# A change to a kernel

A Trainium2 kernel in raw Bass. Each change is traced through the code before it is run; then its result is given, and at the end why.

## The inputs

From the reference program:

~~~python
D_MODEL = 1024
BATCH = 1
SEQ = 256
DEPTH = 2
GRID_W = 64
CTX_LEN = 256
Q_BLOCK = 128
EPS = 1e-6
ROPE_BASE = 10000.0
N_MOD = 6
SC_WIDTH = D_MODEL // 2
SC_IN = 3 * SC_WIDTH
SC_KERNEL = 3
MLA_V = 128
MLA_NOPE = 128
MLA_ROPE = 64
MLA_HEADS = (D_MODEL - SC_WIDTH) // MLA_V
MLA_Q_RANK = 3 * D_MODEL // 8
MLA_KV_RANK = D_MODEL // 4
EVEN_IN = SC_IN + MLA_Q_RANK + MLA_KV_RANK + MLA_ROPE
MLA_SCALE = (MLA_NOPE + MLA_ROPE) ** -0.5
DIFF_WIDTH = 3 * D_MODEL // 4
DIFF_HEAD = 64
DIFF_HEADS = DIFF_WIDTH // (2 * DIFF_HEAD)
DIFF_SCALE = DIFF_HEAD ** -0.5
FNET_WIDTH = D_MODEL - DIFF_WIDTH
FNET_GROUPS = 4
FNET_GROUP_DIM = FNET_WIDTH // FNET_GROUPS
ODD_IN = 3 * DIFF_WIDTH + FNET_WIDTH
D_FF = ((8 * D_MODEL // 3 + 127) // 128) * 128
N_EXPERTS = 8
TOP_K = 2
kernel_name = 'hybrid_diffusion_conv_mla_diffattn_fnet_moe'
_drawn_inputs = setup_inputs
def setup_inputs(seed: int = 0) -> dict:
    key = jax.random.key(seed)
    ks = iter(list(jax.random.split(key, 32)))
    ne, no = (DEPTH + 1) // 2, DEPTH // 2
    D, F, E = D_MODEL, D_FF, N_EXPERTS
    def nrm(shape, std):
        return std * jax.random.normal(next(ks), shape, jnp.float32)
    def gain(shape):
        return 1.0 + nrm(shape, 0.02)
    return {
        'x': nrm((BATCH, SEQ, D), 1.0),
        'c': nrm((BATCH, D), 1.0),
        'ctx': nrm((BATCH, CTX_LEN, D), 1.0),
        'c_ctx': nrm((D,), 1.0),
        'ev_mod_w': nrm((ne, D, N_MOD * D), 0.5 * D ** -0.5),
        'ev_mod_b': nrm((ne, N_MOD * D), 0.02),
        'ev_norm_g': gain((ne, 4, D)),
        'ev_w_in': nrm((ne, D, EVEN_IN), D ** -0.5),
        'ev_conv_w': nrm((ne, SC_KERNEL, SC_WIDTH), SC_KERNEL ** -0.5),
        'ev_q_norm_g': gain((ne, MLA_Q_RANK)),
        'ev_w_uq': nrm((ne, MLA_Q_RANK, MLA_HEADS * (MLA_NOPE + MLA_ROPE)), MLA_Q_RANK ** -0.5),
        'ev_kv_norm_g': gain((ne, MLA_KV_RANK)),
        'ev_w_ukv': nrm((ne, MLA_KV_RANK, MLA_HEADS * (MLA_NOPE + MLA_V)), MLA_KV_RANK ** -0.5),
        'ev_w_out': nrm((ne, D, D), D ** -0.5),
        'ev_ffn_gate': nrm((ne, D, F), D ** -0.5),
        'ev_ffn_up': nrm((ne, D, F), D ** -0.5),
        'ev_ffn_down': nrm((ne, F, D), F ** -0.5),
        'od_mod_w': nrm((no, D, N_MOD * D), 0.5 * D ** -0.5),
        'od_mod_b': nrm((no, N_MOD * D), 0.02),
        'od_norm_g': gain((no, 4, D)),
        'od_w_in': nrm((no, D, ODD_IN), D ** -0.5),
        'od_lambda': nrm((no, 4, DIFF_HEAD), 0.1),
        'od_subln_g': gain((no, 2 * DIFF_HEAD)),
        'od_w_out': nrm((no, D, D), D ** -0.5),
        'od_router': nrm((no, D, E), D ** -0.5),
        'od_exp_gate': nrm((no, E, D, F), D ** -0.5),
        'od_exp_up': nrm((no, E, D, F), D ** -0.5),
        'od_exp_down': nrm((no, E, F, D), F ** -0.5),
    }
def setup_inputs(seed=0):
    import zlib
    import numpy as np
    out = dict(_drawn_inputs(seed))
    spreads = {}
    factors = {'ev_q_norm_g': 4.879, 'ev_kv_norm_g': 7.227, 'od_subln_g': 4.159}
    for name, (base, spread) in spreads.items():
        noise = np.random.default_rng([zlib.crc32(name.encode()), seed]).standard_normal(out[name].shape)
        drawn = base * np.exp(spread * noise) if base else spread * noise
        out[name] = __import__('jax').numpy.asarray(drawn.astype(out[name].dtype))
    for name, factor in factors.items():
        out[name] = (out[name] * factor).astype(out[name].dtype)
    return out
~~~

## The kernel

This version passes the check below. Parts that the changes do not touch are left out, as marked.

~~~python
import math
from contextlib import ExitStack
import concourse.bass as bass
import numpy as np
from concourse import mybir
ALU = mybir.AluOpType
ACT = mybir.ActivationFunctionType
AX = mybir.AxisListType
F32 = mybir.dt.float32
F32R = mybir.dt.float32r
I32 = mybir.dt.int32
P = 128
D = 1024
KD = D // P
TL = 256
T = 512
FF = 2816
NF = FF // P
NE = 8
EPS = 1e-6
HEADS = 4
QR, KVR = 3, 2
MLA_SCALE = (128 + 64) ** -0.5
# ... lines 24 to 27 left out
PIECE = 2048
# ... lines 29 to 32 left out
PER_EXPERT = 33
AHEAD = 3
MOD_LAYER0 = 24
JOINT = 4
M_WOUT, M_GU, M_DOWN, M_OIN, M_OOUT, MAIN = 9, 13, 35, 46, 56, 60
MOE_STREAM = 2 + NE * PER_EXPERT + AHEAD
EARLY_SLOTS = 3
OIN_COLUMNS = (0, 1, 2, 9, 3, 4, 5, 6, 7, 8)
SLOTS = 11
SPLITS = 3
# ... lines 43 to 64 left out
RING_AT = {e: p for p, e in enumerate(RING)}
VEC = {}
_at = 0
for _n, _w in (("cond", 16), ("mod_b0", 96), ("mod_b1", 96), ("norm0", 64), ("norm1", 64), ("conv", 12),
               ("qn", QR), ("kvn", KVR), ("subln", 1), ("lam", 4), ("router", 64)):
# ... lines 70 to 80 stand in the diff
OUT_UNITS = [(0, 0), (0, 1), (1, 0), (2, 0), (3, 0), (1, 1), (2, 1), (3, 1)]
GU_UNITS = [(m, h) for h in range(2) for m in range(3)]
# ... lines 83 to 96 stand in the diff
    return slice(*NORM_COLS.get(n, ALL))
def halves_of(n):
    lo, hi = NORM_COLS.get(n, ALL)
    return range(lo // TL, hi // TL)
# ... lines 101 to 104 left out
def rinv_free(n):
    lo, hi = NORM_COLS.get(n, ALL)
    older = [p for p in ROOTS[:ROOT_AT[n]] if NORM_COLS.get(p, ALL)[0] < hi and lo < NORM_COLS.get(p, ALL)[1]]
    return max([0] + [i + 1 for e, i in T_AT.items() if e[0] in older])
# ... lines 109 to 117 left out
def evac_banks(e):
# ... lines 119 to 121 left out
    pair = 2 * ((i + (kind in ("i", "t"))) % 2)
# ... lines 123 to 128 left out
    for kind, first, count in (("w", 0, WIN), ("g", M_GU, NF), ("i", M_OIN, 10), ("t", M_OOUT, 4)):
# ... lines 130 to 148 left out
def build(nc, x_d, vec_d, cst_d, rope_d, dft_d, uq_d, ukv_d, w_d, out_d):
    sent = nc.dram_tensor("sent", (NE * SLOTS_OF, D), F32).ap()
    back = nc.dram_tensor("back", (NE * SLOTS_OF, D), F32).ap()
    with ExitStack() as ctx:
# ... lines 153 to 155 left out
        def sem(name):
            if name not in sems:
                sems[name] = ctx.enter_context(nc.semaphore(name))
            return sems[name]
        ps = ctx.enter_context(nc.psum_tensor("ps", [P, 8, 512], F32))
# ... lines 161 to 169 left out
        ident, ones, tri, iota, rot = (cst[:, i, :] for i in range(5))
        rope = sb("rope", [P, 2, TL])
        vec = sb("vec", [P, NVEC])
        mod0 = sb("mod0", [P, 48, 2])
        mod1 = sb("mod1", [P, 48, 2])
        scl = sb("scl", [P, 2, 4, KD, 2])
        rinv = sb("rinv", [P, T])
        sq = sb("sq", [P, 2, T])
        t2 = sb("t2", [P, T])
        small = sb("small", [P, 96])
        eps = small[:, 92:93]
# ... lines 181 to 183 left out
        def area(at, *dims):
            n = int(np.prod(dims))
            v = raw[:, H0 + at:H0 + at + n]
            if len(dims) == 2:
                v = v.rearrange("p (a b) -> p a b", a=dims[0])
            if len(dims) == 3:
                v = v.rearrange("p (a b c) -> p a b c", a=dims[0], b=dims[1])
            return v
        t3 = area(15872 + 2 * (JOINT - 1), T)
        tmp = [t2[:, :], t3]
# ... lines 194 to 213 left out
        pick_rows = small[:, 64:64 + 2 * JOINT]
        y_e = area(0, KD, T)
        hid = area(0, NF, T)
        y2_e = area(11264, KD, T)
        q_o = area(0, DH, TL)
        k_o = area(1536, DH, T)
        v_o = area(4608, 4, 768)
        f_o = area(7680, 2, TL)
        mid = area(8192, 4, 256)
        dftc = area(9216, 256)
        dftt = area(9472, 4, 256)
# ... lines 225 to 241 stand in the diff
        out_x = raw[:, 3 * PIECE:4 * PIECE].rearrange("p (k n) -> p k n", k=KD)
        silu_t = lambda g: sq[:, 0, (g % 2) * 256:(g % 2 + 1) * 256]
        hh = lambda g: sq[:, 1, (g % 2) * 256:(g % 2 + 1) * 256]
        def vc(name, a=0, b=None):
            o, w = VEC[name]
            return vec[:, o + a:o + (w if b is None else b)]
# ... lines 248 to 260 stand in the diff
        evac_act, evac_dve = sem("evac_act"), sem("evac_dve")
        sq_ready, ssq_done, root_ready, rinv_ready, t_ready = map(
            sem, ("sq_ready", "ssq_done", "root_ready", "rinv_ready", "t_ready"))
        consts_set = sem("consts_set")
        mod_h, mod_hi, mod_lo, res_done = map(sem, ("mod_h", "mod_hi", "mod_lo", "res_done"))
# ... lines 266 to 288 left out
        def _(sp):
            sp.dma_start(vec[:, :], vec_d).then_inc(vecs_loaded, 16)
            for p, (kind, i) in enumerate(RING):
# ... lines 292 to 295 left out
                if (kind, i) == ("main", 3):
# ... lines 297 to 304 left out
                    sp.dma_start(ukv, ukv_d).then_inc(sem("ukv_loaded"), 16)
                if (kind, i) == ("main", M_OIN + 5):
                    sp.wait_ge(sem("y2_used"), 1)
                    sp.dma_start(dftc, dft_d[:, 0:256]).then_inc(sem("dftc_loaded"), 16)
                    sp.dma_start(dftt, dft_d[:, 256:1280].rearrange("p (a b) -> p a b", a=4)).then_inc(sem("dftt_loaded"), 16)
                if p >= EARLY_SLOTS:
                    before, j = RING[p - EARLY_SLOTS]
                    if before == "main":
                        sp.wait_ge(w_lo, j + 1)
                    else:
                        sp.wait_ge(mod_used, j + 1)
                src = s_main(i) if kind == "main" else s_mod(i)
                sp.dma_start(slot(p % EARLY_SLOTS), w_d[src]).then_inc(landed[p % EARLY_SLOTS], 16)
            still_used = (EARLY_SLOTS, SLOTS - 1, SLOTS - 2)
            for j in [j for j in range(SLOTS) if j not in still_used] + list(still_used):
                if j < EARLY_SLOTS:
# ... lines 321 to 332 stand in the diff
                with sp.Fori(0, turns) as e:
                    for r in range(PER_EXPERT):
                        sp.wait_ge(w_lo, PER_EXPERT * e + (MAIN + J + r - SLOTS + 1))
                        sp.dma_start(slot((J + r) % SLOTS),
                                     w_d[bass.ds(PER_EXPERT * e + (S_MOE + first + r), 1)].rearrange("o p n -> (o p) n")
                                     ).then_inc(landed[(J + r) % SLOTS], 16)
                for i in range(first + PER_EXPERT * turns, PIECES):
                    J_i = J - first + i
                    sp.wait_ge(w_lo, MAIN + J_i - SLOTS + 1)
                    at = i if i < PIECES - 1 else i + 2
                    sp.dma_start(slot(J_i % SLOTS), w_d[S_MOE + at]).then_inc(landed[J_i % SLOTS], 16)
            load(SLOTS, NE - 1, SLOTS)
            sp.wait_ge(sem("count_ready"), 1)
            most = sp.value_load(cnt[0:1, 0:1], min_val=0, max_val=TL)
            with sp.If(most > P):
                sp.wait_ge(sem("out_ready"), 16)
                load(PIECES, NE - 1, 0)
                sp.wait_ge(sem("out_ready"), 32)
# ... lines 351 to 356 left out
        def _(act):
            chain = [0]
            def link(ins):
                chain[0] += 1
                ins.then_inc(sem("act_chain"), 1)
                act.wait_ge(sem("act_chain"), chain[0])
# ... lines 363 to 384 left out
            def squares(n, src, ready=None, chunks=range(KD)):
                for k in chunks:
                    if ready:
                        ready(k)
                    square(n, k, src(k))
            rooted = [0]
            def root(n):
                cols = cols_of(n)
                assert ROOT_AT[n] == rooted[0]
                rooted[0] += 1
                act.wait_ge(ssq_done, last_sq(n))
                if rinv_free(n):
                    act.wait_ge(t_ready, rinv_free(n))
                act.activation(rinv[:, cols], ps[:, bank_of(n), 0:cols.stop - cols.start], ACT.Ln, bias=eps[:, 0:1],
                               scale=1.0 / NORM_DIM.get(n, D)).then_inc(root_ready, 1)
                act.wait_ge(root_ready, ROOT_AT[n] + 1)
                act.activation(rinv[:, cols], rinv[:, cols], ACT.Exp, scale=-0.5).then_inc(rinv_ready, 1)
            def modulate(n, layer, which, shift, k, b):
# ... lines 403 to 405 left out
                for i, c in enumerate(hs):
                    act.activation(b[:, i * TL:(i + 1) * TL], b[:, i * TL:(i + 1) * TL], ACT.Identity,
                                   bias=modv[:, shift + k, c:c + 1], scale=scl[:, layer, which, k, c:c + 1]).then_inc(mod_h, 1)
# ... lines 409 to 433 left out
            for p in range(WIN):
# ... lines 435 to 438 left out
                bank = 2 * (p % 2)
# ... lines 440 to 462 left out
            def attention(name, units, exp, out, begun=None):
                s_ = lambda k: sem(f"{name}_{k}")
                for i in range(len(units) + 3):
# ... lines 466 to 472 left out
                    if 2 <= i <= len(units) + 1:
# ... lines 474 to 478 left out
                        pt, bank = (pt_e, 2) if name == "mla" else (pt_o, 4)
# ... lines 480 to 486 left out
            def exp_e(i):
                n = units[i][2]
                return act.activation(pr_e[:, i % 2, 0:n], ps[:, i % 2, 0:n], ACT.Exp, bias=small[:, 16 + i:17 + i],
                                      scale=MLA_SCALE, accum_out=small[:, 32 + i:33 + i])
# ... lines 491 to 588 left out
            def project(p):
                act.wait_ge(w_used, M_OIN + p + 1)
                bank = evac_banks(("i", p))[0]
# ... lines 592 to 651 left out
            def exp_o(i):
                for m in range(2):
                    ins = act.activation(pr_o[:, i % 2, m, :], ps[:, 2 * ((i + 1) % 2) + m, :], ACT.Exp,
                                         bias=small[:, 16 + 2 * i + m:17 + 2 * i + m], scale=-1.0,
                                         accum_out=small[:, 40 + 2 * i + m:41 + 2 * i + m])
                return ins
            def out_o(u):
                h, j, _, _ = ounits[u]
# ... lines 660 to 669 left out
            def head_root(*groups):
# ... lines 671 to 674 left out
                for n in groups:
                    act.wait_ge(sem("oln"), n + 1)
                    act.activation(two_heads(o_rinv, n), two_heads(o_rinv, n), ACT.Exp, scale=-0.5).then_inc(sem("oroot"), 1)
            attention("diff", ounits, exp_o, out_o, last_piece)
            head_squares(DH // 2 - 1)
            for h in range(DH):
# ... lines 681 to 683 left out
                act.activation(ah[:, h, 0:TL], o_o[:, h, :], ACT.Copy).then_inc(sem("o_hi"), 1)
            def first_split(j):
                act.wait_ge(landed[j], 16 * (early_landings[j] + 1))
                act.wait_ge(w_used, MAIN - SPLITS + j + 1)
                for h in range(2):
                    act.activation(wh[:, j, half(h)], slot(j)[:, half(h)], ACT.Copy).then_inc(w_hi, 1)
            for p in range(4):
# ... lines 691 to 710 stand in the diff
            act.preload_act_table(ACT.Silu)
# ... lines 712 to 726 stand in the diff
                    J = at.J + j
                    act.wait_ge(landed[J % SLOTS], 3 * 16 * e + 16 * (early_landings[J % SLOTS] + J // SLOTS + 1))
                    act.wait_ge(w_used, PER_EXPERT * e + at.used + max(j - SPLITS + 1, 0))
                    for h in range(2):
                        act.activation(wh[:, J % SPLITS, piece_half(h)], slot(J % SLOTS)[:, piece_half(h)], ACT.Copy).then_inc(w_hi, 1)
# ... lines 732 to 736 left out
                def hidden_hi(e, g):
                    act.wait_ge(sem("hid_T"), 11 * e + (at.turned + g + 1))
                    act.activation(sh[:, g % 2, 0:256], ps[:, 5, 0:256], ACT.Copy).then_inc(sem("hT_hi"), 1)
# ... lines 740 to 799 left out
        def _(dve):
            chain = [0]
            def link(ins):
                chain[0] += 1
                ins.then_inc(sem("dve_chain"), 1)
                dve.wait_ge(sem("dve_chain"), chain[0])
            done = [0]
            def split(upto):
                while done[0] <= min(upto, MAIN - 1):
                    s = done[0]
                    for h in range(2):
                        dve.wait_ge(w_hi, 2 * s + h + 1)
                        ins = dve.tensor_tensor(wl[:, s % SPLITS, half(h)], slot(ring_slot("main", s))[:, half(h)],
# ... lines 813 to 815 left out
            def inverse(n):
                dve.wait_ge(rinv_ready, ROOT_AT[n] + 1)
            turned = [0]
            def counted(n, k, ins):
                assert T_AT[n, k] == turned[0]
                turned[0] += 1
                ins.then_inc(t_ready, 1)
# ... lines 823 to 850 left out
            def residual(n, src, layer, which):
                inverse(n)
                W = len(halves_of(n))
                for k in range(KD + 1):
                    if k < KD:
                        if k >= 2:
                            dve.wait_ge(res_done, RES_BEFORE[n] + W * (k - 1))
                        normed(n, src(k), tmp[k % 2][:, 0:W * TL], k)
                    if k:
                        residual_add(n, layer, which, k - 1, tmp[(k - 1) % 2])
            def flat(v):
                return v.rearrange("p a b -> p (a b)")
            def take_modulation(layer, lo, hi):
                split_quads = lambda v: v.rearrange("p (i a m) -> p i a m", a=2, m=4 * JOINT)
                modv = split_quads((mod0, mod1)[layer][:, 2 * lo:2 * hi, :].rearrange("p n s -> p (n s)"))
                bias = split_quads(vc(f"mod_b{layer}", 4 * lo, 4 * hi))
                c0 = 256 + 48 * layer + 2 * lo
                for a in range(2):
                    part = ps[:, 6 + a, c0:c0 + 2 * (hi - lo)].rearrange("p (i m) -> p i m", m=4 * JOINT)
# ... lines 870 to 952 left out
            def rotate(dst, turned, w, signal, buf, heads):
                t = tmp[buf][0:w, 0:heads * TL].rearrange("p (h t) -> p h t", h=heads)
                for h in range(heads):
                    dve.tensor_tensor(t[:, h, :], turned[:, h, :], sinb[0:w, :], ALU.mult)
                    ins = dve.tensor_tensor(dst[:, h, :], dst[:, h, :], cosb[0:w, :], ALU.mult)
# ... lines 958 to 998 left out
            def out_e(u):
                h, j, _, _ = units[u]
# ... lines 1001 to 1090 left out
            modulate(N_O1L)
            sub_residual(N_EFC, range(2, 4))
            split(M_OIN + 2)
            sub_residual(N_EFC, range(4, KD))
            dve.wait_ge(res_done, 4 * KD)
            dve.memset(small[:, 9:10], 0.0).then_inc(sem("y2_used"), 1)
            split(M_OIN + 3)
            def beside(k):
                if k == 4:
                    split(M_OIN + 4)
            modulate(N_O1C, beside)
# ... lines 1102 to 1116 stand in the diff
                    dst = q_o[:, 2 * t:2 * t + 2, :] if t < 3 else k_o[:, 2 * t - 6:2 * t - 4, 0:TL]
                    rotate(dst, ps[:, 4 + (t + 1) % 2, :].rearrange("p (h t) -> p h t", h=2), P, sem("orope_done"), t % 2, 2)
            def four_low():
                dve.wait_ge(sem("four_hi"), 1)
                dve.tensor_tensor(al[:, 6:8, 0:TL], ps[:, 6, :].rearrange("p (a b) -> p a b", a=2),
                                  ah[:, 6:8, 0:TL].bitcast(F32), ALU.subtract).then_inc(sem("four_lo"), 1)
            ounits = diff_units()
            def scaled_o(i):
                at = 40 + 2 * i
                first, second = (pr_o[:, i % 2, m, :] for m in range(2))
                link(dve.tensor_scalar(second, second, small[:, at + 1:at + 2], small[:, 7:8], ALU.mult, ALU.mult))
                return dve.scalar_tensor_tensor(out=first, in0=first, scalar=small[:, at:at + 1], in1=second, op0=ALU.mult, op1=ALU.add)
            attention("diff", ounits, 1.0, scaled_o, lambda u: None, four_low)
            for h in range(DH + 1):
                if h % 2 == 0 and h < DH:
                    dve.wait_ge(sem("oroot"), h // 2 + 1)
                if h < DH:
                    dve.scalar_tensor_tensor(out=o_o[:, h, :], in0=o_o[:, h, :], scalar=small[:, 8:9],
                                             in1=o_rinv[:, h, :], op0=ALU.mult, op1=ALU.mult).then_inc(sem("o_ready"), 1)
                if h:
                    dve.wait_ge(sem("o_hi"), h)
                    dve.tensor_tensor(al[:, h - 1, 0:TL], o_o[:, h - 1, :], ah[:, h - 1, 0:TL].bitcast(F32), ALU.subtract
                                      ).then_inc(sem("o_lo"), 1)
            split(M_OOUT + 3)
            def first_split(j):
                for h in range(2):
                    dve.wait_ge(w_hi, 2 * (MAIN + j) + h + 1)
                    ins = dve.tensor_tensor(wl[:, j, half(h)], slot(j)[:, half(h)], wh[:, j, half(h)].bitcast(F32), ALU.subtract)
                ins.then_inc(w_lo, 1)
# ... lines 1146 to 1160 stand in the diff
            dve.tensor_tensor(ahead, other, own, ALU.is_gt)
            link(dve.tensor_tensor(equal, other, own, ALU.is_equal))
            link(dve.tensor_tensor(equal, equal, lower[:, None, :, :].broadcast_to(pairs), ALU.mult))
# ... lines 1164 to 1186 stand in the diff
            by_expert = [P, 2, NE]
            link(dve.tensor_tensor(ex, ex, picked, ALU.mult))
            link(dve.tensor_reduce(ex_sum, ex, AX.X, ALU.add))
            link(dve.reciprocal(ex_sum, ex_sum))
            link(dve.tensor_tensor(ex, ex, ex_sum[:, :, None].broadcast_to(by_expert), ALU.mult))
            link(dve.scalar_tensor_tensor(out=L, in0=iota[:, None, 0:NE].broadcast_to(by_expert), scalar=float(SLOTS_OF), in1=picked,
                                          op0=ALU.mult, op1=ALU.mult))
            link(dve.tensor_tensor(L, L, rank, ALU.add))
            dve.tensor_reduce(row_max, L, AX.X, ALU.max)
            link(dve.tensor_reduce(row_sum, L, AX.X, ALU.add))
            dve.tensor_scalar(rows_of[:, 2:4], row_max, -1.0, None, ALU.add)
            dve.scalar_tensor_tensor(out=rows_of[:, 0:2], in0=row_sum, scalar=-1.0, in1=row_max, op0=ALU.add, op1=ALU.subtract
                                     ).then_inc(sem("rows_ready"), 1)
            for t in range(2):
                ins = dve.tensor_scalar(back_sel[:, t, :], iota, rank[:, t, NE - 1:NE], -1.0, ALU.subtract, ALU.is_equal)
            link(ins)
            for t in range(2):
                ins = dve.tensor_scalar(back_sel[:, t, :], back_sel[:, t, :], ex[:, t, NE - 1:NE], None, ALU.mult)
            ins.then_inc(sem("back_sel"), 1)
# ... lines 1206 to 1210 left out
            dve.tensor_reduce(gate_first, ex, AX.X, ALU.add).then_inc(sem("gates_ready"), 1)
# ... lines 1212 to 1214 left out
            def sum_rows(count):
                dve.wait_ge(sem("gates_ready"), 1)
                dve.wait_ge(sem("rows_back"), 16 * 4 * count)
                for t in range(2):
                    dve.tensor_scalar(first_row[:, t, :], first_row[:, t, :], gate_first[:, t:t + 1], None, ALU.mult
                                      ).then_inc(sem("rows_summed"), 1)
                for t in range(2):
                    dve.wait_ge(sem("rows_summed"), summed_rows[0] + t + 1)
                    dve.scalar_tensor_tensor(out=last_row[:, t, :], in0=last_row[:, t, :], scalar=gate_last[:, t:t + 1],
                                             in1=first_row[:, t, :], op0=ALU.mult, op1=ALU.add).then_inc(sem("rows_summed"), 1)
                summed_rows[0] += 4
# ... lines 1226 to 1238 stand in the diff
                    J = at.J + j
                    for h in range(2):
                        dve.wait_ge(w_hi, 2 * PER_EXPERT * e + (2 * (MAIN + J) + h + 1))
                        ins = dve.tensor_tensor(wl[:, J % SPLITS, piece_half(h)], slot(J % SLOTS)[:, piece_half(h)],
                                                wh[:, J % SPLITS, piece_half(h)].bitcast(F32), ALU.subtract)
                    ins.then_inc(w_lo, 1)
                def hidden(g, count):
                    dve.wait_ge(sem("moe_silu"), count)
                    gu = ps[:, g % 2, :].rearrange("p (b w c) -> p b w c", b=2, w=2)
                    dve.tensor_tensor(hh(g).rearrange("p (b c) -> p b c", b=2), silu_t(g).rearrange("p (b c) -> p b c", b=2),
                                      gu[:, :, 1, :], ALU.mult).then_inc(sem("moe_hid"), 1)
                def hidden_lo(e, g):
                    dve.wait_ge(sem("hT_hi"), 11 * e + (at.turned + g + 1))
                    dve.tensor_tensor(sl[:, g % 2, 0:256], ps[:, 5, 0:256], sh[:, g % 2, 0:256].bitcast(F32),
                                      ALU.subtract).then_inc(sem("hT_lo"), 1)
# ... lines 1254 to 1275 left out
                    dve.tensor_copy(back_sel_T, ps[:, 2, 0:TL]).then_inc(sem("back_sel_T"), 1)
# ... lines 1277 to 1309 left out
                dve.memset(back_sel_T, 0.0).then_inc(sem("back_sel_T"), 1)
# ... lines 1311 to 1316 left out
        def _(pool):
# ... lines 1318 to 1328 left out
            pool.wait_ge(sem("tok_f32"), len(tok_parts))
# ... lines 1330 to 1372 left out
        def _(pe):
# ... lines 1374 to 1378 left out
            def sum_square(n, k, parts=1, first=None, last=None):
                j = SQ_AT[n, k]
                assert j == summed[0]
                summed[0] += 1
                count = {N_Q: QR, N_KV: KVR, N_EYL: 4, N_EYC: 4}.get(n, KD)
                cols = cols_of(n)
                W = cols.stop - cols.start
                if k == 0 and sums_free(n):
                    pe.wait_ge(root_ready, sums_free(n))
                pe.wait_ge(sq_ready, j + 1)
                for i in range(parts):
                    mm = pe.matmul(ps[:, bank_of(n), 0:W], ones, sq[:, j % 2, i * W:(i + 1) * W], start=(k == 0 and i == 0),
                                   stop=(k == count - 1 and i == parts - 1))
                mm.then_inc(ssq_done, 1)
# ... lines 1393 to 1655 left out
            def scores_o(i):
                h, j, n, _ = ounits[i]
# ... lines 1658 to 1678 left out
                    pe.wait_ge(sem("last_scales"), 1)
                    pe.matmul(ps[:, 6, 0:NE], ones, router_shift, start=True, stop=True).then_inc(sem("shift_logits"), 1)
# ... lines 1681 to 1690 left out
            for c in range(2):
                for n in range(4):
                    t, part = n // 2, n % 2
# ... lines 1694 to 1696 left out
            pe.wait_ge(evac_act, evacs(("i", OIN - 1), "act"))
            pe.wait_ge(sem("orope_done"), 6)
            def head_sums(n):
                pe.wait_ge(sem("osq_ready"), n + 1)
                pe.matmul(ps[:, HEAD_SUMS[n], :], ones, o_sq[:, 2 * n:2 * n + 2, :], start=True, stop=True).then_inc(sem("ossq_done"), 1)
            def early_norms(i):
                if i == 2:
                    pe.wait_ge(sem("four_lo"), 1)
                if i == len(ounits) + 1:
                    pe.wait_ge(sem("diff_exp"), len(ounits))
                    for n in range(DH // 2 - 1):
# ... lines 1708 to 1741 stand in the diff
                pe.wait_ge(sem("sel_ready"), 1)
                for h in range(2):
                    for k in range(4 * h, 4 * h + 4):
                        for t in range(2):
                            if k == 4 * h:
# ... lines 1747 to 1753 stand in the diff
                    mm = pe.transpose(ps[:, 6 + k // 4, (k % 4) * P:(k % 4 + 1) * P], came[:, k // 2, (k % 2) * P:(k % 2 + 1) * P], ident)
                mm.then_inc(sem("xe_ps"), 1)
            first_gather()
            pe.wait_ge(sem("count_ready"), 1)
            most = pe.value_load(cnt[0:1, 0:1], min_val=0, max_val=TL)
            def experts(no):
# ... lines 1760 to 1768 left out
                def down(J, g, e, halves=False):
                    b = J % SPLITS
                    pe.wait_ge(w_lo, PER_EXPERT * e + (MAIN + J + 1))
                    pe.wait_ge(sem("hT_lo"), 11 * e + (at.turned + g + 1))
# ... lines 1773 to 1785 left out
                def body(e, order, turn):
                    for q, (kind, g, half) in enumerate(order):
                        J = at.J + 2 + q
                        if (kind, g, half) == ("gu", 0, 0):
                            pe.wait_ge(sem("xe_h"), e + (at.done + 1))
                            pe.wait_ge(sem("xe_l"), e + (at.done + 1))
# ... lines 1792 to 1807 left out
                    pe.wait_ge(sem("xe_h"), at.done)
                    pe.wait_ge(sem("xe_l"), at.done)
                for half in range(2):
                    if not no:
                        pe.wait_ge(sem("first_xe_h"), half + 1)
                        pe.wait_ge(sem("first_xe_l"), half + 1)
# ... lines 1814 to 1824 left out
                pe.wait_ge(sem("back_sel_T"), no + 1)
# ... lines 1826 to 1858 left out
def _constants():
# ... lines 1860 to 1875 left out
    rope = np.stack([np.cos(ang), np.sin(ang)], 1).astype(np.float32)
# ... lines 1877 to 1884 left out
    both = np.stack([np.cos(a), -np.sin(a)]) / norm
    dft[:, 256:] = both.reshape(2, 2, P, TL).transpose(2, 1, 0, 3).reshape(P, 1024)
    return cst, rope, dft
def kernel(x, c, ctx, c_ctx, ev_mod_w, ev_mod_b, ev_norm_g, ev_w_in, ev_conv_w, ev_q_norm_g, ev_w_uq,
# ... lines 1889 to 1904 left out
    cst, rope, dft = _constants()
# ... lines 1906 to 1917 left out
    for part in (_columns(A(ev_w_out)[0]), _columns(np.concatenate([g, u], 2).reshape(D, 2 * FF)), _rows(A(ev_ffn_down)[0]),
                 _columns(A(od_w_in)[0]), _columns(A(od_w_out)[0])):
# ... lines 1920 to 1924 left out
        both = np.stack([gate[e].reshape(D, NF, P), up[e].reshape(D, NF, P)], 2)
        both = both.reshape(2, 4, P, 11, 512).transpose(3, 0, 2, 1, 4).reshape(11, 2, P, PIECE)
# ... lines 1927 to 1933 left out
        first = pieces[0:2] if e == 0 else pieces[PER_EXPERT * e - 1:PER_EXPERT * e + 1]
# ... lines 1935 to 1946 left out
~~~

## The check

Each version is built for the chip and then run in the instruction-level simulator with its race detector on. The run must end, and the outputs must be finite and agree with the reference within bounds. A version can fail by a data race, a semaphore race, a deadlock, NaN or inf, wrong values, a read of memory that it has not written, or a refusal by the build. The simulator fills memory that was never written with NaN and refuses most reads of bytes that still belong to an earlier tile.

## Change 1, to the kernel above

~~~diff
--- before.py
+++ after.py
@@ -70,11 +70,11 @@
     VEC[_n] = (_at, _w)
     _at += _w
 NVEC = _at
-N_E1, N_Q, N_KV, N_EYL, N_EYC, N_E2L, N_E2C, N_EFL, N_EFC, N_O1L, N_O1C, N_OY, N_O2 = range(13)
+N_E1, N_Q, N_KV, N_EYL, N_EYC, N_E2L, N_E2C, N_EFL, N_EFC, N_O1L, N_O1C, N_OY = range(12)
 LATENT, CONTEXT, ALL = (0, TL), (TL, T), (0, T)
 NORM_DIM = {N_Q: QR * P, N_KV: KVR * P}
 NORM_COLS = {N_EYL: LATENT, N_E2L: LATENT, N_EYC: CONTEXT, N_E2C: CONTEXT, N_EFL: LATENT, N_EFC: CONTEXT, N_O1L: LATENT,
-             N_O1C: CONTEXT, N_OY: LATENT, N_O2: LATENT}
+             N_O1C: CONTEXT, N_OY: LATENT}
 NORM_BANK = {N_EYC: 5, N_E2C: 5, N_EFC: 5, N_O1C: 5}
 def each(n, count=KD):
     return [(n, k) for k in range(count)]
@@ -83,14 +83,15 @@
 EY = (N_EYL, N_EYC)
 SQ_ORDER = (each(N_E1) + each(N_Q, QR) + each(N_KV, KVR) + [(EY[h], p) for p, h in OUT_UNITS[:6]] + each(N_E2L)[:6]
             + [(N_EYC, 2)] + each(N_E2L)[6:] + [(N_EYC, 3)] + each(N_E2C) + each(N_EFL) + each(N_EFC)
-            + each(N_O1L) + each(N_O1C) + each(N_OY) + each(N_O2))
+            + each(N_O1L) + each(N_O1C) + each(N_OY))
 T_ORDER = (each(N_E1) + each(N_Q, QR) + each(N_KV, KVR) + each(N_EYL)
            + [e for k in range(KD) for e in ((N_E2L, k), (N_EYC, k))] + each(N_E2C)
-           + each(N_EFL) + each(N_EFC)[:2] + each(N_O1L) + each(N_EFC)[2:] + each(N_O1C) + each(N_OY))
-ROOTS = [N_E1, N_Q, N_KV, N_EYL, N_E2L, N_EYC, N_E2C, N_EFL, N_EFC, N_O1L, N_O1C, N_OY, N_O2]
+           + each(N_EFL) + each(N_EFC)[:2] + each(N_O1L) + each(N_EFC)[2:] + each(N_O1C) + each(N_OY, KD // 2))
+ROOTS = [N_E1, N_Q, N_KV, N_EYL, N_E2L, N_EYC, N_E2C, N_EFL, N_EFC, N_O1L, N_O1C, N_OY]
 SQ_AT, T_AT, ROOT_AT = ({e: i for i, e in enumerate(order)} for order in (SQ_ORDER, T_ORDER, ROOTS))
 RES_BEFORE = {N_E1: 0, N_EYL: 0, N_EYC: KD, N_E2L: KD, N_E2C: 2 * KD, N_EFL: 2 * KD, N_EFC: 3 * KD,
-              N_O1L: 3 * KD, N_O1C: 4 * KD, N_OY: 4 * KD, N_O2: 5 * KD}
+              N_O1L: 3 * KD, N_O1C: 4 * KD, N_OY: 4 * KD}
+RES_ALL = 4 * KD + KD // 2
 MOD_BEFORE = {N_E1: 0, N_E2L: KD, N_E2C: 2 * KD, N_O1L: 3 * KD, N_O1C: 4 * KD}
 MOD_H_BEFORE = {N_E1: 0, N_E2L: 2 * KD, N_E2C: 3 * KD, N_O1L: 4 * KD, N_O1C: 5 * KD}
 def cols_of(n):
@@ -225,17 +226,15 @@
         o_o = area(10496, DH, TL)
         pr_o = area(12032, 2, 2, T)
         pt_o = area(14080, 2, T)
-        shiftB = area(14336, 4, 256)
         tok = area(12288, 2, D)
         zeros = area(11264, D)
         sel = t2[:, 256:512].rearrange("p (t s) -> p t s", t=2)
         back_sel = rinv[:, 256:512].rearrange("p (t s) -> p t s", t=2)
-        logit_rows, back_sel_T = t2[0:NE, 0:TL], t2[:, 0:TL]
+        back_sel_T = t2[:, 0:TL]
         tok_parts = [(t, h) for h in range(2) for t in range(2)]
         o_sq = area(7680, DH, TL)
         o_rinv = o_sq
         y_o = area(0, KD, TL)
-        scaled_x = x[:, :, TL:T]
         xeh, xel = (a[:, 4:6, :].rearrange("p a b -> p (a b)").rearrange("p (k s) -> p k s", k=KD) for a in (ah, al))
         came, y = (x[:, a:a + 4, TL:T] for a in (0, 4))
         first_row, last_row, spare_row = (raw[:, n * PIECE:(n + 1) * PIECE].rearrange("p (t f) -> p t f", t=2) for n in range(3))
@@ -248,13 +247,19 @@
         router = vc("router").rearrange("p (k e) -> p k e", k=KD)
         lower = vc("mod_b0", 0, 64).rearrange("p (a b) -> p a b", a=NE)
         router_shift, shift_logits = vc("mod_b0", 64, 72), vc("mod_b0", 72, 80)
-        diag = sq[:, :, :].rearrange("p a (b c) -> p (a b) c", c=P)
+        xe_first = [sq[:, h, :] for h in range(2)]
+        xe_next = [rope[:, :, :].rearrange("p a b -> p (a b)"), rinv[:, :]]
         def eight(at):
             return small[:, at:at + 16].rearrange("p (t e) -> p t e", t=2)
         L, ex, picked, rank = eight(16), eight(32), eight(48), eight(64)
         top, neg_top, ex_sum, tok_rinv, gate_first, gate_last = (small[:, at:at + 2] for at in (10, 12, 14, 80, 82, 84))
         row_max, row_sum, half_eps, out_rinv = (small[:, at:at + 2] for at in (86, 88, 90, 94))
         half_ss = small[:, 16:20]
+        tok_ss, tok_sum = small[:, 64:70].rearrange("p (t n) -> p t n", t=2), small[:, 72:74]
+        ss_parts = ((0, 4), (4, 6), (6, KD))
+        def turned(t, a, b):
+            bank, first = (2 * t, 0) if a < 4 else (2 * t + 1, 4) if a < 6 else (7 - 3 * t, 6)
+            return ps[:, bank, (a - first) * P:(b - first) * P]
         vecs_loaded, x_loaded, even_loaded, odd_loaded = map(sem, ("vecs_loaded", "x_loaded", "even_loaded", "odd_loaded"))
         landed = [sem(f"landed{i}") for i in range(SLOTS)]
         w_hi, w_lo, w_used = map(sem, ("w_hi", "w_lo", "w_used"))
@@ -321,12 +326,10 @@
                     sp.wait_ge(w_lo, MAIN - EARLY_SLOTS + j + 1)
                 if j == EARLY_SLOTS + 1:
                     sp.wait_ge(sem("o_lo"), DH)
-                if j == EARLY_SLOTS:
-                    sp.wait_ge(res_done, RES_BEFORE[N_O2])
-                if j == SLOTS - 1:
-                    sp.wait_ge(sem("tok_f32"), len(tok_parts))
+                if j in (EARLY_SLOTS, SLOTS - 1):
+                    sp.wait_ge(res_done, RES_ALL)
                 if j == SLOTS - 2:
-                    sp.wait_ge(sem("first_ps"), 2)
+                    sp.wait_ge(sem("first_ps"), KD)
                     sp.wait_ge(sem("rows_moved"), 16 * SENT)
                 sp.dma_start(slot(j), w_d[S_MOE + j]).then_inc(landed[j], 16)
             def load(J, turns, first):
@@ -691,20 +694,29 @@
                 s = M_OOUT + p
                 split(s + 2)
                 if p == 0:
-                    act.wait_ge(sem("shift_ps"), 1)
-                    act.activation(shiftB.rearrange("p a b -> p (a b)"), ps[:, 6:8, :].rearrange("p a b -> p (a b)"),
-                                   ACT.Copy).then_inc(sem("shift_ready"), 1)
+                    act.wait_ge(sem("last_scales"), 1)
                 act.wait_ge(w_used, s + 1)
                 bank = evac_banks(("t", p))[0]
                 squares(N_OY, lambda k: ps[:, bank + k % 2, 0:TL], chunks=(2 * p, 2 * p + 1))
-                act.activation(y_o[:, 2 * p:2 * p + 2, :], ps[:, bank:bank + 2, 0:TL], ACT.Copy).then_inc(evac_act, 1)
+                for k in (2 * p, 2 * p + 1):
+                    ins = act.activation(y_o[:, k, :], ps[:, bank + k % 2, 0:TL], ACT.Copy, scale=scl[:, 1, 1, k, 0:1])
+                ins.then_inc(evac_act, 1)
                 if p in (1, 2):
                     first_split(p - 1)
             root(N_OY)
-            for k in range(KD):
-                squares(N_O2, lambda k: x[:, k, 0:TL], lambda k: act.wait_ge(res_done, 4 * KD + k + 1), chunks=(k,))
-                act.activation(scaled_x[:, k, :], x[:, k, 0:TL], ACT.Copy, scale=scl[:, 1, 2, k, 0:1]).then_inc(sem("x_scaled"), 1)
-            root(N_O2)
+            for n, (a, b) in enumerate(ss_parts):
+                act.wait_ge(sem("tok_ps"), n + 1)
+                for t in range(2):
+                    act.activation(tok[:, t, a * P:b * P], turned(t, a, b), ACT.Square, accum_out=tok_ss[:, t, n:n + 1]).then_inc(sem("tok_squared"), 1)
+            act.wait_ge(sem("tok_summed"), 1)
+            act.activation(tok_rinv, tok_sum, ACT.Ln, bias=eps[:, 0:1], scale=1.0 / D).then_inc(sem("tok_ln"), 1)
+            act.wait_ge(sem("tok_ln"), 1)
+            act.activation(tok_rinv, tok_rinv, ACT.Exp, scale=-0.5).then_inc(sem("tok_root"), 1)
+            act.wait_ge(sem("tok_root"), 1)
+            for t, h in tok_parts:
+                for a, b in ss_parts[h:2 * h + 1]:
+                    ins = act.activation(tok[:, t, a * P:b * P], turned(t, a, b), ACT.Copy, scale=tok_rinv[:, t:t + 1])
+                ins.then_inc(sem("tok_f32"), 1)
             act.wait_ge(sem("top_ready"), 1)
             for t in range(2):
                 act.activation(ex[:, t, :], L[:, t, :], ACT.Exp, bias=neg_top[:, t:t + 1]).then_inc(sem("ex_ready"), 1)
@@ -712,15 +724,25 @@
             first_split(2)
             act.wait_ge(sem("count_ready"), 1)
             most = act.value_load(cnt[0:1, 0:1], min_val=0, max_val=TL)
+            def modulated(v, k):
+                act.activation(v[k // 4][:, (k % 4) * P:(k % 4 + 1) * P], ps[:, 6 + k // 4, (k % 4) * P:(k % 4 + 1) * P], ACT.Identity,
+                               bias=mod1[:, 24 + k, 0:1], scale=scl[:, 1, 2, k, 0:1]).then_inc(sem("xe_v"), 1)
+            def rounded(v, h):
+                return act.activation(xeh[:, 4 * h:4 * h + 4, :].rearrange("p a b -> p (a b)"), v[h], ACT.Copy)
             def first_gathered():
-                for h in range(2):
-                    act.wait_ge(sem("first_ps"), h + 1)
-                    act.activation(xeh[:, 4 * h:4 * h + 4, :].rearrange("p a b -> p (a b)"), ps[:, 6 + h, :], ACT.Copy
-                                   ).then_inc(sem("first_xe_h"), 1)
+                for k in range(KD):
+                    act.wait_ge(sem("first_ps"), k + 1)
+                    modulated(xe_first, k)
+                    if k % 4 == 3:
+                        act.wait_ge(sem("xe_v"), k + 1)
+                        rounded(xe_first, k // 4).then_inc(sem("first_xe_h"), 1)
             def gathered(count):
                 act.wait_ge(sem("xe_ps"), count)
-                act.activation(xeh[:, :, :].rearrange("p a b -> p (a b)"),
-                               ps[:, 6:8, :].rearrange("p a b -> p (a b)"), ACT.Copy).then_inc(sem("xe_h"), 1)
+                for k in range(KD):
+                    modulated(xe_next, k)
+                act.wait_ge(sem("xe_v"), KD * count + KD)
+                rounded(xe_next, 0)
+                rounded(xe_next, 1).then_inc(sem("xe_h"), 1)
             def experts(no):
                 at = Pass(no)
                 def split_next(e, j):
@@ -1102,15 +1124,13 @@
             dve.wait_ge(sem("mod_cols"), N_MOD // JOINT)
             take_modulation(1, GAP_MODS - MOD_LAYER0, N_MOD - MOD_LAYER0)
             link(scale_pre(1, 2, 32))
+            link(dve.tensor_tensor(router, router, scl[:, 1, 2, :, 0:1].broadcast_to([P, KD, NE]), ALU.mult))
             scale_post(1, 3, 40).then_inc(sem("last_scales"), 1)
             for p in range(OIN_F, OIN):
                 split(M_OIN + p + 2)
                 if p == 5:
                     dve.wait_ge(sem("shift_logits"), 1)
                     dve.tensor_copy(shift_logits, ps[:, 6, 0:NE]).then_inc(sem("shift_taken"), 1)
-                if p == 7:
-                    dve.tensor_tensor(diag, ident[:, None, :].broadcast_to([P, KD, P]),
-                                      mod1[:, 24:24 + KD, 0:1].broadcast_to([P, KD, P]), ALU.mult).then_inc(sem("diag_ready"), 1)
                 t = p - OIN_F
                 if t < 6:
                     dve.wait_ge(sem("orope_ps"), t + 1)
@@ -1146,15 +1166,25 @@
             first_split(0)
             first_split(1)
             dve.wait_ge(evac_act, evacs(("t", 3), "act"))
-            residual(N_OY, lambda k: y_o[:, k, :], 1, 1)
-            inverse(N_O2)
+            inverse(N_OY)
+            pair = lambda v: v.rearrange("p (a b) -> p a b", a=2)
+            for p in range(KD // 2):
+                if p >= 2:
+                    dve.wait_ge(res_done, RES_BEFORE[N_OY] + p - 1)
+                two = slice(2 * p, 2 * p + 2)
+                counted(N_OY, p, dve.tensor_tensor(pair(tmp[p % 2]), y_o[:, two, :], rinv[:, None, 0:TL].broadcast_to([P, 2, TL]), ALU.mult))
+                dve.wait_ge(t_ready, T_AT[N_OY, p] + 1)
+                dve.tensor_tensor(x[:, two, 0:TL], x[:, two, 0:TL], pair(tmp[p % 2]), ALU.add).then_inc(res_done, 1)
+            dve.wait_ge(sem("tok_squared"), 2 * len(ss_parts))
+            dve.tensor_reduce(tok_sum, tok_ss, AX.X, ALU.add).then_inc(sem("tok_summed"), 1)
             dve.wait_ge(sem("logits_ps"), 1)
-            dve.tensor_tensor(logit_rows, ps[0:NE, 5, 0:TL], rinv[0:NE, 0:TL], ALU.mult).then_inc(sem("logit_rows"), 1)
-            dve.wait_ge(sem("logits_T"), 1)
-            link(dve.tensor_tensor(L, ps[:, 6, 0:16].rearrange("p (t e) -> p t e", t=2), shift_logits[:, None, :].broadcast_to([P, 2, NE]), ALU.add))
+            dve.wait_ge(sem("tok_root"), 1)
+            for t in range(2):
+                ins = dve.scalar_tensor_tensor(out=L[:, t, :], in0=ps[:, 5 + t, 0:NE], scalar=tok_rinv[:, t:t + 1], in1=shift_logits,
+                                               op0=ALU.mult, op1=ALU.add)
+            link(ins)
             link(dve.tensor_reduce(top, L, AX.X, ALU.max))
             dve.tensor_scalar(neg_top, top, -1.0, None, ALU.mult).then_inc(sem("top_ready"), 1)
-            dve.tensor_copy(tok_rinv, ps[:, 6, 16:18]).then_inc(sem("tok_rinv"), 1)
             pairs = [P, 2, NE, NE]
             other, own = L[:, :, None, :].broadcast_to(pairs), L[:, :, :, None].broadcast_to(pairs)
             ahead, equal = (t2[:, at:at + 128].rearrange("p (t a b) -> p t a b", t=2, a=NE) for at in (0, 128))
@@ -1164,23 +1194,11 @@
             link(dve.tensor_tensor(ahead, ahead, equal, ALU.add))
             link(dve.tensor_reduce(rank, ahead, AX.X, ALU.add))
             dve.tensor_scalar(picked, rank, 1.5, None, ALU.is_lt).then_inc(sem("mask_ready"), 1)
-            dve.wait_ge(sem("mask_ready"), 1)
-            dve.wait_ge(sem("shift_ready"), 1)
-            dve.wait_ge(sem("tok_ps"), 1)
-            dve.wait_ge(sem("tok_rinv"), 1)
-            def tokens(t, h):
-                dve.scalar_tensor_tensor(out=tok[:, t, 512 * h:512 * h + 512], in0=ps[:, 2 * t + h, :], scalar=tok_rinv[:, t:t + 1],
-                                         in1=shiftB[:, 2 * h:2 * h + 2, :].rearrange("p a b -> p (a b)"), op0=ALU.mult, op1=ALU.add
-                                         ).then_inc(sem("tok_f32"), 1)
-            for t, h in tok_parts[0:2]:
-                tokens(t, h)
             dve.wait_ge(sem("rank_ps"), 1)
-            link(dve.scalar_tensor_tensor(out=flat(rank), in0=ps[:, 4, 16:32], scalar=1.0, in1=flat(picked), op0=ALU.add, op1=ALU.mult))
+            link(dve.scalar_tensor_tensor(out=flat(rank), in0=ps[:, 6, 16:32], scalar=1.0, in1=flat(picked), op0=ALU.add, op1=ALU.mult))
             for t in range(2):
                 ins = dve.tensor_scalar(sel[:, t, :], iota, rank[:, t, 0:1], -1.0, ALU.subtract, ALU.is_equal)
             ins.then_inc(sem("sel_ready"), 1)
-            for t, h in tok_parts[2:4]:
-                tokens(t, h)
             dve.wait_ge(sem("rank_ps"), 2)
             dve.tensor_reduce(cnt[:, :], ps[:, 5, 32:40], AX.X, ALU.max).then_inc(sem("count_ready"), 1)
             dve.wait_ge(sem("ex_ready"), 2)
@@ -1226,13 +1244,14 @@
             def first_gathered():
                 for h in range(2):
                     dve.wait_ge(sem("first_xe_h"), h + 1)
-                    part = slice(4 * h, 4 * h + 4)
-                    dve.tensor_tensor(flat(xel[:, part, :]), ps[:, 6 + h, :], flat(xeh[:, part, :]).bitcast(F32), ALU.subtract
-                                      ).then_inc(sem("first_xe_l"), 1)
+                    remainder(xe_first, h).then_inc(sem("first_xe_l"), 1)
+            def remainder(v, h):
+                part = slice(4 * h, 4 * h + 4)
+                return dve.tensor_tensor(flat(xel[:, part, :]), v[h], flat(xeh[:, part, :]).bitcast(F32), ALU.subtract)
             def gathered(count):
                 dve.wait_ge(sem("xe_h"), count)
-                dve.tensor_tensor(flat(xel[:, :, :]), ps[:, 6:8, :].rearrange("p a b -> p (a b)"), flat(xeh[:, :, :]).bitcast(F32),
-                                  ALU.subtract).then_inc(sem("xe_l"), 1)
+                remainder(xe_next, 0)
+                remainder(xe_next, 1).then_inc(sem("xe_l"), 1)
             def experts(no):
                 at = Pass(no)
                 def split_next(e, j):
@@ -1708,34 +1727,24 @@
                         head_sums(n)
             attention("diff", ounits, scores_o, lambda u, b: v_o[:, b, ounits[u][0] * P:(ounits[u][0] + 1) * P],
                       lambda u, b: pr_o[:, u % 2, 0, b * P:(b + 1) * P], early_norms, 1, 1)
-            pe.wait_ge(sem("diag_ready"), 1)
             pe.wait_ge(sem("diff_out"), len(ounits))
-            for k in range(KD):
-                mm = pe.matmul(ps[:, 6 + k // 4, (k % 4) * P:(k % 4 + 1) * P], ones, diag[:, k, :], start=True, stop=True)
-            mm.then_inc(sem("shift_ps"), 1)
             head_sums(DH // 2 - 1)
             out_pieces(M_OOUT, TL, N_OY, lambda k: pe.wait_ge(sem("o_lo"), min(k + 1, DH)))
             pe.wait_ge(evac_act, evacs(("t", 3), "act"))
             for k in range(KD):
-                sum_square(N_O2, k)
-                pe.wait_ge(sem("x_scaled"), k + 1)
-                mm = pe.matmul(ps[0:NE, 5, 0:TL], router[:, k, :], scaled_x[:, k, :], start=(k == 0), stop=(k == KD - 1))
-                if k == KD - 1:
-                    mm.then_inc(sem("logits_ps"), 1)
+                if k % 2 == 0:
+                    pe.wait_ge(res_done, RES_BEFORE[N_OY] + k // 2 + 1)
                 for t in range(2):
-                    mm = pe.transpose(ps[:, 2 * t + k // 4, (k % 4) * P:(k % 4 + 1) * P], scaled_x[:, k, t * P:(t + 1) * P], ident)
-            mm.then_inc(sem("tok_ps"), 1)
-            pe.wait_ge(rinv_ready, ROOT_AT[N_O2] + 1)
-            for t in range(2):
-                pe.matmul(ps[:, 6, 16 + t:17 + t], rinv[0:1, t * P:(t + 1) * P], ident[0:1, 0:1], start=True, stop=True)
-            pe.wait_ge(sem("logit_rows"), 1)
-            for t in range(2):
-                mm = pe.matmul(ps[:, 6, 8 * t:8 * t + 8], logit_rows[:, t * P:(t + 1) * P], ident[0:NE, 0:NE], start=True, stop=True)
-            mm.then_inc(sem("logits_T"), 1)
+                    mm = pe.transpose(turned(t, k, k + 1), x[:, k, t * P:(t + 1) * P], ident)
+                if k + 1 in [b for _, b in ss_parts]:
+                    mm.then_inc(sem("tok_ps"), 1)
+                for t in range(2):
+                    mm = pe.matmul(ps[:, 5 + t, 0:NE], x[:, k, t * P:(t + 1) * P], router[:, k, :], start=(k == 0), stop=(k == KD - 1))
+            mm.then_inc(sem("logits_ps"), 1)
             pe.wait_ge(sem("mask_ready"), 1)
             both = small[:, 48:64]
-            pe.matmul(ps[:, 4, 16:32], tri, both, start=True, stop=False)
-            pe.matmul(ps[:, 4, 24:32], ones, both[:, 0:8], start=False, stop=True).then_inc(sem("rank_ps"), 1)
+            pe.matmul(ps[:, 6, 16:32], tri, both, start=True, stop=False)
+            pe.matmul(ps[:, 6, 24:32], ones, both[:, 0:8], start=False, stop=True).then_inc(sem("rank_ps"), 1)
             pe.matmul(ps[:, 5, 32:40], ones, both[:, 0:8], start=True, stop=False)
             pe.matmul(ps[:, 5, 32:40], ones, both[:, 8:16], start=False, stop=True).then_inc(sem("rank_ps"), 1)
             def first_gather():
@@ -1747,7 +1756,7 @@
                                 pe.wait_ge(sem("tok_f32"), 2 * h + t + 1)
                             mm = pe.matmul(ps[:, 6 + h, (k % 4) * P:(k % 4 + 1) * P], tok[:, t, k * P:(k + 1) * P], sel[:, t, :],
                                            start=(t == 0), stop=(t == 1))
-                    mm.then_inc(sem("first_ps"), 1)
+                        mm.then_inc(sem("first_ps"), 1)
             def gather(count):
                 pe.wait_ge(sem("came"), 16 * count)
                 for k in range(KD):
~~~

### Trace

1. The hunks, in order.
- Tables: N_O2 leaves SQ_ORDER, ROOTS and RES_BEFORE. N_OY has 4 entries in T_ORDER. RES_ALL = 4*8+4 = 36.
- Views: `shiftB`, `logit_rows`, `scaled_x` and `diag` go. `xe_first` (sq), `xe_next` (rope, rinv), `tok_ss`, `tok_sum`, `ss_parts` and `turned` come (banks 0, 1, 7 for t=0; 2, 3, 4 for t=1).
- SP: slots 3 and 10 wait for `res_done` 36; slot 9 waits for `first_ps` 8.
- ACT: the gate scale moves into the `y_o` copy. Token squares, the root and the copies into `tok` are new. Gathered tiles go through `modulated`, counted by `xe_v`.
- DVE: `router` is scaled in place, the residual goes in pairs, logits come from banks 5 and 6, and `rank` is read from bank 6.
- DVE expert part: `remainder` reads SBUF views.
- PE: transposes and logits per k, rank into bank 6, and `first_ps` incremented once per k.

2. Tables. The N_OY loop runs p = 0..3 and `counted(N_OY, p, ...)` matches `each(N_OY, KD // 2)`. At p=2 the wait is `res_done` 32+1, so the add that read `tmp[0]` has ended before it is rewritten; at p=3 it is 34. The last increment makes 36 = RES_ALL. `rinv[:, None, 0:TL]` broadcast to [P,2,256] matches `pair(tmp)`, 512 columns. This closes.

3. Gate scale. `scl[:, 1, 1, k, 0:1]` is read by ACT after `act.wait_ge(sem("last_scales"), 1)`. Squares still read unscaled PSUM, as the norm needs. The product y·gate·rinv is the former residual term. This closes.

4. Router. Is `router` scaled before `router_shift` is formed from it? The lines that form `router_shift` are left out, so no finding rests on them. The new multiply follows `link(scale_pre(1, 2, 32))` and is itself linked, so PE reads the scaled router much later, behind `res_done`. The shapes [P,8,8] and [P,8,1] broadcast agree.

5. Slots. Is y_o still in use when slot 3 is refilled? The last read of y_o precedes the add that makes `res_done` 36. The buffer t3, `tmp[1]`, is likewise last read by that add. Slot 9 waits for `first_ps` 8, the new total, and for `rows_moved`. This closes.

6. Transposes by hand. At k=0 PE waits for `res_done` 33 and writes bank 0 (t=0) and bank 2 (t=1), columns 0:128. At k=3 the same banks take columns 384:512, and `tok_ps` becomes 1. At k=4,5 banks 1 and 3 are written, and `tok_ps` becomes 2. At k=6,7 banks 7 and 4 are written, and `tok_ps` becomes 3. ACT squares part n only after `tok_ps` n+1, when PE has moved to other banks. Logits accumulate in banks 5 and 6, which no transpose touches, so no start flag clears their bits. Reader and writer never share a bank here.

7. Token norm. Six squares make `tok_squared` 6; DVE waits for `2 * len(ss_parts)` = 6. `tok_ss` occupies small 64:70 and `tok_sum` 72:74, inside `rank` (64:80). `rank` is first written after `tok_root`, when both have been read. The squares' dump in `tok` is overwritten by the copies, ordered by `tok_summed`. ACT, DVE and PE wait in a chain without a cycle: `res_done`, `tok_ps`, `tok_squared`, `tok_summed`, `tok_ln`, `tok_root`.

8. Copies into `tok`. `ss_parts[h:2 * h + 1]` gives one part for h=0 and two for h=1, and `tok_f32` counts (0,0), (1,0), (0,1), (1,1). PE's first gather writes bank 7 at h=1 only after `tok_f32` 3, so after ACT's read of bank 7 for t=0. Bank 6 holds rank at 16:32, and DVE reads it before `sel_ready`, for which PE waits. This closes.

9. First gather. The increment is now indented under k: `mm.then_inc(sem("first_ps"), 1)` fires after each k. ACT does `act.wait_ge(sem("first_ps"), k + 1)` and then `modulated(xe_first, k)`, which reads `ps[:, 6 + k // 4, ...]`. Can ACT read a bank that PE is still writing? At k=0, `first_ps` reaches 1 after the t=1 matmul. ACT may then read bank 6, columns 0:128. PE meanwhile issues k=1 with no wait, because the `tok_f32` wait stands only under `if k == 4 * h`, and writes bank 6, columns 128:256. The same happens for k=1,2 against k=2,3, and for k=4..6 in bank 7. Before the change the increment came once per h, after the whole bank was written.

10. Are disjoint columns enough? The Trainium skill's PSUM page says two engines on the same bank and quadrant at once collide even at disjoint columns, and asks for semaphores by bank rather than by address. Both accesses span all 128 partitions, hence all four quadrants. No semaphore makes PE's k=1 matmuls wait for ACT's read of k=0. ACT's read of k=0 waits only for the semaphore, and at that increment PE still has three further pairs of matmuls for that bank, so nothing keeps the two from overlapping. Step 6 shows the contrast, since there the parts are laid out bank by bank. This suspicion does not close.

11. Later gathers. `gathered(count)` waits for `xe_ps` after all eight transposes, so it has no such overlap. `xe_v` is 8 after the first gather and 8·count+8 after gather `count`, matching `KD * count + KD`. PE waits for `xe_l` before it uses a tile, which protects `xe_next` from the next gather.

12. `xe_next[1]` is all of rinv, and `back_sel` is rinv 256:512. Are the transposes of `back_sel` done before the second gather? PE's lines that read `back_sel` are left out, so this stays open. `xe_first` in sq is overwritten by `silu_t` only after the first gate group ends, and that group needs `first_xe_l` 2. This closes for sq.

13. Ranking. The order of waits shows no deadlock, and the arithmetic of logits and modulation agrees with the former form. The fault met first is step 9: ACT reads bank 6 while PE writes its next columns, with nothing ordering the two. What could still let it pass is a detector that compares bytes and not banks. The likelier forecast is a report of a PSUM bank conflict in the first gather.

Verdict before the run: it fails with a data race (chance of passing: 40 in 100).

### Result

The version failed with a data race.

~~~text
PsumBankConflict: PSUM bank conflict (core 0): Activation READ(ps) and the earlier PE WRITE(ps) both use PSUM bank 6, partitions 0-31, and nothing orders them: the earlier instruction is PE instruction #4204 and engine Activation is only synchronized with PE instructions through #4198.
Prior Instruction I-10719 :  PE Matmult out=[dt.float32@ps_set+3456:[[4096, 128], [1, 128]]] in=[dt.float32@t2_set+384:[[512, 128], [1, 128]], dt.float32@raw_set+19840:[[22534, 128], [1, 128]]] start_tensor_calc=False stop_tensor_calc=True tile_size=(128, 128) tile_position=(0, 0)  update:S[first_ps]++1
Current Instruction I-2369 : ACT Activation wait:S[first_ps]>=1 out=[dt.float32@sq_set:[[1024, 128], [1, 128]]] in=[dt.float32@ps_set+3072:[[4096, 128], [1, 128]], dt.float32@mod1_set+48:[[96, 128], [1, 1]], dt.float32@scl_set+96:[[128, 128], [1, 1]], 0] func=ActivationFunctionType.Identity  update:S[xe_v]++1
~~~

## Trying a fix

Steps 9 and 10 found this. Activation I-2369 reads bank 6 from 3072 behind first_ps>=1, synchronized only through PE #4198; PE #4204, I-10719, writes that bank from 3456. A repair must make Activation wait for the half's fourth increment, its bank's last; the per-k count may stay.

~~~diff
--- before.py
+++ after.py
@@ -732,5 +732,5 @@
             def first_gathered():
                 for k in range(KD):
-                    act.wait_ge(sem("first_ps"), k + 1)
+                    act.wait_ge(sem("first_ps"), 4 * (k // 4) + 4)
                     modulated(xe_first, k)
                     if k % 4 == 3:
~~~

Activation now waits for 4 before the first gather's reads of bank 6 and for 8 before any read of bank 7, so PE has left each bank when it is read. The total stays 8, which SP's wait for KD still meets, and PE does not wait on these reads within the gather, so no cycle arises. The remaining risks were hidden by the first fault: xe_next overwrites back_sel in rinv, and router_shift rests on left-out lines. Chance of passing: 77 in 100.

The patched version passed the check.

In the patched version the check reports no unordered pair of accesses to bank 6 or 7; the version was not run on a chip. The patch cures the fault and gives up only the overlap within a bank: ACT still reads bank 6 while PE fills bank 7. The counts 1 to 3 and 5 to 7 of `first_ps` now release no read. "Any read of bank 7" goes too far: the earlier copies from `turned(0, 6, 8)` read it behind `tok_ps`. "A repair must make Activation wait" also goes too far: PE could instead wait for `xe_v` before it writes the next columns of the bank.

## Why change 1 failed

The deciding rule is in the Trainium skill's PSUM page: engines must be kept apart by bank and quadrant, even at disjoint columns. Before the change the one increment per h protected these lines. That page measured TensorE writes against ScalarE reads raising `PSUM_COLLISION` with wrong data read, so a chip would be expected to do the same whenever the accesses overlap (not run).

The trace in hindsight. Steps 9 and 10 decided it. The PE write that the message names is the t=1 matmul of k=3, the last of the "three further pairs of matmuls" of step 10.

Recounted: `RES_ALL` 36, six `tok_squared`, three `tok_ps`, `first_ps` 8 and `xe_v` 8·count+8 hold, and the patched version keeps all of them. The result settles step 13's doubt whether the detector compares banks. Step 4 (forming `router_shift`) and step 12 (`back_sel` in rinv) rested on left-out lines; the patch touches neither, and the patched version passed the check.

To carry over. When a semaphore increment from TensorE to a PSUM reader is made finer, check whether any later TensorE write that does not wait for the released read falls in the same bank and quadrant. If one does, order the two: let the reader wait for the last such write, let the write wait for the read, or place the output in another bank or quadrant.
